# A change to a kernel

A Trainium2 kernel in Tile. Each change is traced through the code before it is run; then its result is given, and at the end why.

## The inputs

From the reference program:

~~~python
D_MODEL = 1024
BATCH = 1
SEQ = 1024
DEPTH = 1
DEC_BATCH = 8
DEC_SEQ = 1
PAST_LEN = 8192
PAGE_SIZE = 128
N_MEM = 256
RWKV_HEAD = 64
RWKV_HEADS = D_MODEL // RWKV_HEAD
RWKV_WIDTH = RWKV_HEADS * RWKV_HEAD
DECAY_LORA = 64
AAA_LORA = 64
GATE_LORA = 128
RWKV_PROJ = 3 * RWKV_WIDTH + DECAY_LORA + AAA_LORA + GATE_LORA
GN_EPS = 64e-5
LRU_WIDTH = D_MODEL
LRU_BLOCKS = 16
LRU_BLOCK = LRU_WIDTH // LRU_BLOCKS
CONV_WIDTH = 4
LRU_C = 8.0
N_BRANCH = 2
PROJ_WIDTH = RWKV_PROJ + 2 * LRU_WIDTH + N_BRANCH * D_MODEL
XA_HEADS = 4
XA_HEAD = D_MODEL // XA_HEADS
D_FF = 2816
DN_ALPHA = (2.0 * DEPTH) ** 0.25
DN_BETA = (8.0 * DEPTH) ** -0.25
LN_EPS = 1e-5
kernel_name = "hybrid_rwkv7_rglru_gated_decoder_step"
F32 = jnp.float32
~~~

The reference program's inputs, by name, type and shape:

~~~text
x_prompt: float32 [1, 1024, 1024]
x_sample: float32 [8, 1, 1024]
mem_prompt: float32 [1, 256, 1024]
cache_mem_k: float32 [1, 8, 256, 4, 256]
cache_mem_v: float32 [1, 8, 256, 4, 256]
state_rwkv: float32 [1, 8, 16, 64, 64]
state_rwkv_shift: float32 [1, 8, 3328]
state_lru: float32 [1, 8, 1024]
state_conv: float32 [1, 8, 3, 1024]
ln_g: float32 [1, 4, 1024]
ln_b: float32 [1, 4, 1024]
ffn1_wi: float32 [1, 1024, 5632]
ffn1_wo: float32 [1, 2816, 1024]
ffn2_wi: float32 [1, 1024, 5632]
ffn2_wo: float32 [1, 2816, 1024]
w_in: float32 [1, 1024, 7424]
shift_mu: float32 [1, 3328]
decay_w0: float32 [1, 1024]
decay_w2: float32 [1, 64, 1024]
aaa_a0: float32 [1, 1024]
aaa_a2: float32 [1, 64, 1024]
gate_g2: float32 [1, 128, 1024]
k_k: float32 [1, 1024]
k_a: float32 [1, 1024]
r_k: float32 [1, 16, 64]
gn_g: float32 [1, 1024]
gn_b: float32 [1, 1024]
conv_w: float32 [1, 4, 1024]
conv_b: float32 [1, 1024]
lru_wr: float32 [1, 16, 64, 64]
lru_br: float32 [1, 1024]
lru_wi: float32 [1, 16, 64, 64]
lru_bi: float32 [1, 1024]
lru_lambda: float32 [1, 1024]
w_mix_out: float32 [1, 1024, 1024]
xa_wq: float32 [1, 1024, 1024]
xa_wk: float32 [1, 1024, 1024]
xa_wv: float32 [1, 1024, 1024]
xa_wo: float32 [1, 1024, 1024]
~~~

## The kernel

This version passes the check below. Parts that the changes do not touch are left out, as marked.

~~~python
import itertools
import math
from contextlib import ExitStack
from types import SimpleNamespace
import concourse.bass as bass
import concourse.tile as tile
from concourse import mybir
from concourse._compat import with_exitstack
F32 = mybir.dt.float32
F32R = mybir.dt.float32r
AF = mybir.ActivationFunctionType
ALU = mybir.AluOpType
PSUM = bass.MemoryType.PSUM
D = 1024
NP = 1024
NS = 8
NT = NP + NS
DFF = 2816
KT = D // 128
# ... lines 20 to 24 left out
CH3 = [(0, 344), (344, 344), (688, 344)]
# ... lines 26 to 63 left out
def more_weights(S, ctx, raw=3, hl=3):
    for seq, nm, n, x in (("rawseq", "wraw", 1, raw), ("hlseq", "whl", 3, hl)):
        xp = ctx.enter_context(S.tc.tile_pool(name="x" + nm, bufs=x))
        S.hlx = xp
        setattr(S, seq, itertools.cycle([xp] * x + [getattr(S, nm)] * n))
def raw_tile(S):
    return next(S.rawseq).tile([128, 2 * HN], F32, tag="raw", name="raw")
def split_half(S, src, nm="w", hp=None, view=lambda t: t, to=None):
    nc = S.nc
    raw = raw_tile(S)[:, :512]
    S.wdma.dma_start(out=view(raw), in_=src)
    if to is None:
        hp = hp or next(S.hlseq)
        to = [hp.tile([128, 512], F32R, tag=nm + x, name=nm + x) for x in "hl"]
    hi, lo = to
    nc.scalar.activation(out=hi, in_=raw, func=AF.Identity)
    nc.vector.tensor_tensor(out=lo, in0=raw, in1=hi.bitcast(F32), op=ALU.subtract)
    return hi, lo
def load_split(S, src, nm="w", hp=None):
    return [split_half(S, src[:, 512 * i:512 * i + 512], nm, hp) for i in range(2)]
def ahead(S, src):
    S.rawseq = itertools.cycle([S.wraw])
    S.ahead = load_split(S, src, hp=S.whl)
# ... lines 87 to 91 left out
    wh, wl = w
    nc.tensor.matmul(ps, wh, xh, start=first, stop=False)
    nc.tensor.matmul(ps, wh, xl, start=False, stop=False)
    nc.tensor.matmul(ps, wl, xh, start=False, stop=last)
def gemm_tile(S, ps, w, xh, xl, c0, n, kt=KT):
# ... lines 97 to 110 left out
def ln_finish(S, st, li, c0, n, final=None, keep=None):
    S.pend.append((c0, c0 + n))
    return ln_stream(S, st, li, c0, n, final, keep)
def ln_stream(S, st, li, c0, n, final, keep):
# ... lines 115 to 129 left out
    for k in range(KT):
        d = acc[:, k, c0:c0 + n]
        nc.vector.tensor_tensor(out=d, in0=d, in1=mu[:, :n], op=ALU.subtract)
        sq.append(S.lnp.tile([128, 344], F32, tag="lnq", name="lnq", bufs=3))
# ... lines 134 to 175 left out
class UpForms:
    def __init__(self, S, ctx):
        self.S = S
        pool = ctx.enter_context(S.tc.tile_pool(name="ft", bufs=1))
        self.T = {i: [pool.tile([128, 4, 2 * HN], F32R, name="T%d%s" % (i, x)) for x in "hl"] for i in (2, 3, 4)}
        self.tmp = ctx.enter_context(S.tc.tile_pool(name="ftt", bufs=2))
    def build(self):
        S = self.S
        nc, acc = S.nc, S.acc
        sub = lambda o, a, b, by=nc.vector: by.tensor_tensor(out=o, in0=a, in1=b, op=ALU.subtract)
        for p in range(2):
            yield from settled(S, 2 * HN * p, 2 * HN)
            N1, N2 = (slice(2 * HN * p + HN * i, 2 * HN * p + HN * i + HN) for i in range(2))
            N = slice(HN * p, HN * p + HN)
            to = lambda i, k: [t[:, k, N] for t in self.T[i]]
# ... lines 191 to 204 left out
        S = self.S
# ... lines 206 to 213 left out
        c0 = 2 * HN * p + HN * c
        return [t[:, r + k, c0:c0 + HN] for t in (self.S.HH, self.S.HL)]
def ffn(S, octx, wi, wo, li, src, pre=(), final=None, keep=None, after=None):
    nc, tc = S.nc, S.tc
    HID = S.dram.tile([JT, 128, NT], F32, name="HID%d" % li)
    with ExitStack() as ctx:
# ... lines 220 to 226 left out
        X = UpForms(S, uctx)
        tmp = pool(uctx, "ftmp", 2)
# ... lines 229 to 255 left out
        def left(j):
# ... lines 257 to 264 left out
            def parts(x):
                hp = next(S.hlseq)
                to = [hp.tile([128, 512], F32R, tag="w" + y, name="w" + y) for y in "hl"]
# ... lines 268 to 323 left out
        hd, wt = {}, {}
        S.hlseq = itertools.cycle([S.whl] * 2 + [S.hlx] * 2)
        def loads(js, to=None):
            for j in js:
                hd[j] = to() if to else (S.HH[:, j % KT, :], S.HL[:, j % KT, :])
                for p in range(2):
                    N = slice(2 * HN * p, 2 * HN * p + 2 * HN)
# ... lines 331 to 336 left out
        S.norms = Norms(S, octx)
        hlast = pool(ctx, "fhl", 3)
        xw = pool(ctx, "fwo", 5)
        S.hlseq = itertools.cycle([S.hlx] * 2 + [xw] * 2 + [S.whl] * 3 + [xw] * 3 + [S.hlx] * 2)
# ... lines 341 to 353 left out
        def down_last(js, ni, st):
            for m in range(KT):
                down_tile(js, m, ni, st)
                yield
        banks = itertools.cycle([ps])
        last = lambda: [hlast.tile([128, NT], F32R, tag="h" + x, name="h" + x) for x in "hl"]
        for g, js in enumerate(groups[:-1]):
            loads(groups[g + 1], last if g + 2 == len(groups) else None)
            for m in range(KT):
                for ni in range(3):
                    down_tile(js, m, ni)
            if 2 <= g < 6:
                for k in (2 * g - 4, 2 * g - 3):
                    for p in range(2):
                        a = S.acc[:, k, 2 * HN * p:2 * HN * p + 2 * HN]
                        x = raw_tile(S)
                        nc.sync.dma_start(out=x, in_=src[k, :, 2 * HN * p:2 * HN * p + 2 * HN])
# ... lines 371 to 374 left out
        for ni in range(3):
            st = SimpleNamespace()
            weave((down_last(groups[-1], ni, st), KT), *pre)
            pre = [(ln_finish(S, st, li, *CH3[ni], final, keep), LN_STEPS)]
    return pre
def setup(ctx, tc, I):
    nc = tc.nc
    S = SimpleNamespace(tc=tc, nc=nc, pend=[])
    S.const = ctx.enter_context(tc.tile_pool(name="const", bufs=1))
    S.hp = ctx.enter_context(tc.tile_pool(name="hp", bufs=1))
    S.wraw = ctx.enter_context(tc.tile_pool(name="wraw", bufs=1))
    S.whl = ctx.enter_context(tc.tile_pool(name="whl", bufs=3))
    S.wdma = nc.sync
    S.dram = ctx.enter_context(tc.tile_pool(name="dram", bufs=1, space=bass.MemoryType.DRAM))
    S.ones_d = S.const.tile([128, 128], F32, name="ones_d")
    nc.vector.memset(S.ones_d, 1.0 / D)
    S.lng = S.const.tile([128, 4, KT], F32, name="lng")
    S.lnb = S.const.tile([128, 4, KT], F32, name="lnb")
    nc.sync.dma_start(out=S.lng, in_=I["ln_g"])
    nc.sync.dma_start(out=S.lnb, in_=I["ln_b"])
    S.mhalf = S.const.tile([128, 8], F32, name="mhalf")
    nc.vector.memset(S.mhalf, -0.5)
    S.ident = S.const.tile([128, 128], F32, name="ident")
    nc.sync.dma_start(out=S.ident, in_=I["cst"][:, 0:128])
    S.HH = S.hp.tile([128, KT, NT], F32R, name="HH")
    S.HL = S.hp.tile([128, KT, NT], F32R, name="HL")
    return S
def load_x(S, xT, c0, n):
    nc = S.nc
    S.pend.append((c0, c0 + n))
    def stream():
        for k in range(KT):
# ... lines 407 to 409 left out
            nc.vector.tensor_tensor(out=S.HL[:, k, c0:c0 + n], in0=a, in1=S.HH[:, k, c0:c0 + n].bitcast(F32),
                                    op=ALU.subtract)
# ... lines 412 to 414 left out
class Norms:
    def __init__(self, S, ctx):
        self.ctx = ctx.enter_context(ExitStack())
        pool = lambda name, **k: self.ctx.enter_context(S.tc.tile_pool(name=name, side="right", **k))
        S.acc = pool("acc", bufs=1).tile([128, KT, NT], F32, name="acc")
        S.lnp = pool("lnp", bufs=1)
        ps = pool("lnps", bufs=2, space=PSUM)
        S.lnps = lambda: ps.tile([128, 512], F32, tag="ln", name="ln")
    def close(self):
# ... lines 424 to 432 stand in the diff
    STT = lambda o, a, s, b, op0, op1: nc.vector.scalar_tensor_tensor(out=o, in0=a, scalar=s, in1=b, op0=op0,
                                                                    op1=op1)
    TSC = lambda o, a, s1, s2, op0, op1: nc.vector.tensor_scalar(out=o, in0=a, scalar1=s1, scalar2=s2, op0=op0,
                                                               **({"op1": op1} if op1 is not None else {}))
    ACT = lambda o, a, f=AF.Identity, **kw: nc.scalar.activation(out=o, in_=a, func=f, **kw)
    half = (slice(0, 64), slice(64, 128))
    with ExitStack() as ctx:
        cp = ctx.enter_context(tc.tile_pool(name="mc", bufs=1))
        dr = ctx.enter_context(tc.tile_pool(name="mdr", bufs=2, space=DRAM))
# ... lines 442 to 444 left out
        psg = lambda n: pst("g", n, 2)
        psi = lambda n: pst("m", n, 1)
        psm = lambda n: pst("m", n, 1)
        pss = lambda n: pst("sc", n, 2)
# ... lines 449 to 454 left out
        for i, t in enumerate((mask, ones1, ones64)):
# ... lines 456 to 459 left out
        V = {nm: vec[:, i, :] for i, nm in enumerate(
            ("w0", "a0", "kk", "ka", "rk", "gng", "gnb", "cb", "br", "bi", "lam", "cw0", "cw1", "cw2", "cw3"))}
# ... lines 462 to 466 left out
        TSC(oka, V["ka"], -0.5, 1.0, ALU.mult, ALU.add)
        hv = {}
        for nm in ("w0", "a0", "ka", "br", "bi"):
            hv[nm] = cp.tile([128, 8], F32, name="h" + nm)
            TSC(hv[nm], V[nm], 0.5, None, ALU.mult, None)
# ... lines 472 to 474 left out
        ACT(sa, V["lam"], AF.Abs)
# ... lines 476 to 478 left out
        TTo(sa, sa, sb, ALU.mult)
        TTo(sb, sa, sa, ALU.mult)
        nc.vector.memset(sd, 1.0 / 17)
        for q in (15, 13, 11, 9, 7, 5, 3, 1):
            TTo(sd, sd, sb, ALU.mult)
            TSC(sd, sd, 1.0 / q, None, ALU.add, None)
        STT(sa, sa, 2.0, sd, ALU.mult, ALU.mult)
        TSC(sb, V["lam"], -1.0, 0.0, ALU.mult, ALU.max)
        TTo(sa, sa, sb, ALU.add)
        TSC(sp8, sa, 4.0, None, ALU.mult, None)
        TSC(nsp8, sa, -4.0, None, ALU.mult, None)
        shs = cp.tile([128, 26, 8], F32, name="shs")
        nc.sync.dma_start(out=shs, in_=I["shift"])
        lst = cp.tile([128, 8, 8], F32, name="lst")
        nc.sync.dma_start(out=lst, in_=I["lru"])
        cst = cp.tile([128, 8, 3, 8], F32, name="cst")
        nc.sync.dma_start(out=cst, in_=I["conv"])
        TTs = [cp.tile([128, 8, 64], F32, name="TT%d" % i) for i in range(2)]
# ... lines 497 to 513 stand in the diff
        def tiles(p):
            return ((p, GR, AF.Identity, 1.0), (8 + p, GK, AF.Identity, 1.0), (16 + p, GV, AF.Identity, 1.0),
                    (26 + p, GL, AF.Identity, 1.0), (34 + p, GE, AF.Gelu_apprx_tanh, 1.0), (50 + p, G1, AF.Tanh, 0.5),
                    (42 + p, G0, AF.Tanh, 0.5))
        def ends(p, early):
            for i in range(3 if early else 0):
                nc.sync.dma_start(out=O["shift"][:, 8 * i + p, :], in_=GD[p][:, i, NP - 1:NT])
            if not early:
# ... lines 522 to 539 stand in the diff
            ep_ = c2.enter_context(tc.tile_pool(name="lorae", bufs=2))
            lps = c2.enter_context(tc.tile_pool(name="lorap", bufs=6, space=PSUM))
            psl = lambda n: lps.tile([128, 512], F32, tag="g", name="g")[:, :n]
            R = [lp.tile([128, 1 + NT], F32, name="LR%d" % i) for i in range(2)]
            X = [lp.tile([128, NT], F32, name="LX%d" % i) for i in range(2)]
            L = [[lp.tile([128, NT], F32R, name="L%s%d" % (x, i)) for x in "HL"] for i in range(2)]
            def low_in(i, w, cs):
                for c0, n in cs:
                    q = psl(n)
                    yield from cols(w, c0, n, q)
                    ACT(R[i][:, 1 + c0:1 + c0 + n], q)
                    ACT(X[i][:, c0:c0 + n], q, scale=omu[:, 24 + i:25 + i])
            def first():
                w = [S.ahead] + [load_split(S, I["w_in"][mt]) for mt in (25, *(x[0] for x in tiles(0)[:2]))]
                for cs in ([c] for c in CH3):
                    for i in range(2):
                        yield from low_in(i, w[i], cs)
                    for i in range(2):
                        yield from project(0, *tiles(0)[i], w[2 + i], cs, psl, lp)
            def low_out():
                for i in range(2):
                    r, x, (xh, xl) = R[i], X[i], L[i]
                    m1 = mu[:, 24 + i:25 + i]
                    nc.vector.memset(r[:, 0:1], 0.0)
                    STT(x[:, 0:NP], r[:, 0:NP], m1, x[:, 0:NP], ALU.mult, ALU.add)
                    STT(x[:, NP:NT], shs[:, 24 + i, :], m1, x[:, NP:NT], ALU.mult, ALU.add)
                    nc.sync.dma_start(out=O["shift"][:, 24 + i, :], in_=r[:, NP:NT + 1])
# ... lines 567 to 571 left out
                    TTo(xl, x, xh.bitcast(F32), ALU.subtract)
                    yield
                    yield
                for p in range(S.npairs):
# ... lines 576 to 580 left out
                    TTo(ll, lw, lh.bitcast(F32), ALU.subtract)
                    for c0, n in CH3:
                        t = ep_.tile([128, 3, 344], F32, tag="t", name="t")[:, :, :n]
                        for i, (P_, x) in enumerate(((half[0], 0), (half[1], 0), (slice(0, 128), 1))):
# ... lines 585 to 593 left out
                        nc.sync.dma_start(out=GD[p][:, GZ:GA + 1, c0:c0 + n], in_=t[:, 0:2])
                        nc.sync.dma_start(out=GD[p][:, GG, c0:c0 + n], in_=t[:, 2])
                        yield
            def rest():
                for p, i in ((0, 2), (1, 0), (1, 1), (1, 2)):
                    x = tiles(p)[i]
                    yield from project(p, *x, load_split(S, I["w_in"][x[0]]), CH3, psl, lp)
                    if i == 2:
                        ends(p, True)
                ready.update((p, i) for p in range(2) for i in range(3))
# ... lines 604 to 616 stand in the diff
        def inv_norm(sq, ob, c, op, q, r, tag, wait=2):
            q = q.rearrange("p (t h) -> p t h", h=2)
            for t in range(2):
                nc.tensor.matmul(q[:, t, :], sq[:, 128 * t:128 * t + 128], ob, start=True, stop=True)
            v = tmp(tag, 4, 2)
            TSC(v, q.rearrange("p t h -> p (t h)"), c, None, op, None)
            nc.gpsimd.tensor_tensor(out=v, in0=v, in1=mhalf[:, 0:4], op=ALU.pow)
            ACT(sq.rearrange("p (g c) -> p g c", c=64), v.unsqueeze(2).to_broadcast([128, 4, 64]))
            for _ in range(wait):
# ... lines 626 to 631 left out
        def stage(U, i):
            p, n, P, st = U.p0 + i, U.n, Ps[U.p0 + i], U.st
            col = lambda t: t[:, p:p + 1]
            c0, w = NCW[n]
            assert all((p, j) in ready for j in range(3))
            R = ta.tile([128, 3, 265], F32, tag="R", name="R", bufs=1)
            if n == 0:
                nc.vector.memset(R[:, :, 0:1], 0.0)
                nc.sync.dma_start(out=R[:, :, 1:1 + w], in_=GD[p][:, 0:3, 0:w])
            else:
                nc.sync.dma_start(out=R[:, :, 0:1 + w], in_=GD[p][:, 0:3, c0 - 1:c0 + w])
            za = ta.tile([128, 2, 264], F32, tag="za", name="za", bufs=1)
            nc.sync.dma_start(out=za[:, :, :w], in_=GD[p][:, GZ:GA + 1, c0:c0 + w])
            xs = []
            for j in range(3):
                x = tmp("x%d" % j)[:, :w]
                mt = 8 * j + p
                ACT(x, R[:, j, 1:1 + w], scale=omu[:, mt:mt + 1])
                STT(x[:, 0:256], R[:, j, 0:256], mu[:, mt:mt + 1], x[:, 0:256], ALU.mult, ALU.add)
                if n == 3:
                    STT(x[:, 256:264], shs[:, mt, :], mu[:, mt:mt + 1], x[:, 256:264], ALU.mult, ALU.add)
                xs.append(x)
                yield
            xr, xk, xv = xs
            sg, a = za[:, 0, :w], za[:, 1, :w]
            ku, s2 = tmp("ku")[:, :w], tmp("s2")[:, :w]
            ACT(ku, xk, scale=col(V["kk"]))
            ACT(s2, ku, AF.Square)
            yield
            rs = yield from inv_norm(s2[:, 0:256], ob1, 1e-24, ALU.max, psm(4), lambda: psm(256), "ivs")
            ept = tmp("ep")
            va = ept[:, :w]
            if n == 3:
                P.sv = t1.tile([128, 6, 8], F32, tag="sv", name="sv", bufs=4)
                P.sg = t1.tile([128, 3, 8], F32, tag="sg", name="sg", bufs=4)
                nc.vector.tensor_copy(out=P.sv[:, 3, :], in_=ku[:, 256:264])
                nc.vector.tensor_copy(out=P.sv[:, 4, :], in_=a[:, 256:264])
            TTo(ku[:, 0:256], ku[:, 0:256], rs, ALU.mult)
            ACT(va, a, scale=col(hv["ka"]), bias=col(oka))
            TTo(xk, xk, va, ALU.mult)
            STT(a[:, 0:256], a[:, 0:256], 1.0, ku[:, 0:256], ALU.add, ALU.mult)
            yield
            STT(s2, xk, col(V["rk"]), xr, ALU.mult, ALU.mult)
# ... lines 675 to 685 stand in the diff
            nc.vector.tensor_tensor_scan(out=cs, data0=rst, data1=sg[:, 0:256], initial=0.0, op0=ALU.mult,
                                         op1=ALU.add)
            cs3 = c3(cs)
            nc.vector.tensor_copy(out=ref[:, 4 * n:4 * n + 4], in_=cs3[:, :, 31])
            TTo(cs3, cs3, ref[:, 4 * n:4 * n + 4].unsqueeze(2).to_broadcast([128, 4, 64]), ALU.subtract)
            nc.vector.tensor_copy(out=dend[:, 4 * n:4 * n + 4], in_=cs3[:, :, 63])
            if n == 3:
                for j, t in ((0, xr), (2, xk), (5, xv)):
                    nc.vector.tensor_copy(out=P.sv[:, j, :], in_=t[:, 256:264])
                ACT(P.sv[:, 1, :], sg[:, 256:264], AF.Exp, scale=-C0)
            yield
            sgm = sg[:, 0:256]
            TTo(sgm, cs, sgm, ALU.subtract)
            ACT(ep, cs, AF.Exp, scale=-C0)
            ACT(cs, cs, AF.Exp, scale=C0)
# ... lines 701 to 703 left out
            BN = ta.tile([128, 4, 3, 64], F32, tag="BN", name="BN")
            STT(AR[:, :, 0, :], c3(ku), -1.0, c3(sgm), ALU.mult, ALU.mult)
            TTo(AR[:, :, 1, :], c3(xr), c3(ep), ALU.mult)
            STT(BN[:, :, 0, :], c3(a), 0.5, c3(cs), ALU.mult, ALU.mult)
            TTo(BN[:, :, 1, :], c3(xk), c3(cs), ALU.mult)
            yield
            nc.gpsimd.tensor_copy(out=BN[64:128, :, 2, :], in_=BN[64:128, :, 0, :])
            SC, BK, QZ = [], [], U.QZ[:, i]
            bn = lambda h, c: BN[half[h], c, h:h + 2, :].rearrange("p x s -> p (x s)")
            q = [pss(512).rearrange("p (c t) -> p c t", t=128) for _ in range(2)]
            for c in range(4):
                for h in range(2):
                    nc.tensor.matmul(q[h][:, c, :], bn(h, c), AR[half[h], c, :, :].rearrange("p x s -> p (x s)"),
                                     start=True, stop=True)
            for h in range(2):
                sc = st.tile([128, 4, 128], F32, tag="SC%d" % h, name="SC%d" % h)
                TTo(sc, q[h], mask.unsqueeze(1).to_broadcast([128, 4, 128]), ALU.mult)
                for b in range(2):
                    r0 = 64 * h + 32 * b
                    nc.sync.dma_start(out=U.D1[b, h, 4 * i:4 * i + 4].rearrange("c s t -> s c t"),
                                      in_=sc[r0:r0 + 32, :, 32 * b:32 * b + 32])
                ACT(U.L21[64 * h:64 * h + 32, 4 * i:4 * i + 4, :], sc[64 * h:64 * h + 32, :, 32:64])
                SC.append(sc)
                yield
            q = [pss(256).rearrange("p (c t) -> p c t", t=64) for _ in range(2)]
            for c in range(4):
                for h in range(2):
                    nc.tensor.transpose(q[h][:, c, :], bn(h, c), ident[half[h], half[h]])
            for h in range(2):
                bk = st.tile([128, 4, 64], F32, tag="BK%d" % h, name="BK%d" % h)
                ACT(bk, q[h])
                BK.append(bk)
# ... lines 736 to 739 left out
            for c2 in range(2):
                for h in range(2):
                    ACT(QZ[half[1 - h], c2::2, h, :], q[half[c2], :, 64 * h:64 * h + 64])
            if n == 0:
                for h in range(2):
                    nc.vector.memset(QZ[half[h], 0, h, :], 0.0)
            U.AR.append(AR)
            U.SC.append(SC)
            U.BK.append(BK)
        def inverse(U):
            TT = U.TT
            iv = ta.tile([128, 32, 32], F32, tag="iv", name="iv")
# ... lines 752 to 754 left out
            tq = ta.tile([128, 8, 32], F32, tag="tq", name="tq")
            pr = ta.tile([128, 256], F32, tag="pr", name="pr")
            nc.sync.dma_start(out=tq, in_=I["cst"][:, 768:1024].rearrange("p (a b) -> p a b", b=32))
            for i in range(1, 32):
# ... lines 759 to 761 left out
                nc.vector.tensor_reduce(out=tq[:, 0:m, i], in_=pv, axis=mybir.AxisListType.X, op=ALU.add)
# ... lines 763 to 768 left out
            TB = ta.tile([128, 4, 32], F32, tag="TB", name="TB")
            for h in range(2):
                for b in range(2):
                    r0 = 64 * h + 32 * b
                    nc.sync.dma_start(out=TT[r0:r0 + 32, :, 32 * b:32 * b + 32], in_=D2[b, h].rearrange("c s i -> s c i"))
                    nc.sync.dma_start(out=TB[r0:r0 + 32], in_=D2[1, h, b::2].rearrange("c s i -> s c i"))
            for _ in range(17):
                yield
            TN = ta.tile([128, 8, 32], F32, tag="TN", name="TN")
            M1 = ta.tile([128, 256], F32, tag="pr", name="M1").rearrange("p (c s) -> p c s", s=64)
            q = psi(256).rearrange("p (c s) -> p c s", s=64)
            for h in range(2):
                B0 = slice(64 * h, 64 * h + 32)
                nc.vector.transpose(out=TN[B0], in_=TT[B0, :, 0:32])
                for c in range(0, 8, 2):
                    nc.tensor.matmul(q[half[h], c // 2, :], U.L21[B0, c:c + 2, :].rearrange("p c t -> p (c t)"),
                                     TN[B0, c:c + 2, :].rearrange("p c s -> p (c s)"), start=True, stop=True)
            yield
            TTo(M1, q, S.bd32.unsqueeze(1).to_broadcast([128, 4, 64]), ALU.mult)
            q = psi(128).rearrange("p (c s) -> p c s", s=32)
            for h in range(2):
                for c in range(4):
                    nc.tensor.matmul(q[half[h], c, :], M1[half[h], c, :], TB[half[h], c, :], start=True, stop=True)
            for h in range(2):
                for b in range(2):
                    r0 = 64 * h + 32 * b
                    ACT(TT[64 * h:64 * h + 32, b::2, 32:64], q[r0:r0 + 32])
            yield
            for i in range(2):
                for h in range(2):
                    ACT(U.SC[i][h][half[h], :, 0:64], U.AR[i][half[h], :, 0, :])
        def branch(p, n, P):
            col = lambda t: t[:, p:p + 1]
            c0, w = NCW[n]
            while (p, G1) not in ready:
                yield
            if n == 0:
                P.wg = ta.tile([128, 2, 128], F32, tag="wg", name="wg", bufs=2)
                nc.sync.dma_start(out=P.wg, in_=I["lruw"][p])
            wg = P.wg
            cb = tmp("cb", 267)
            if n == 0:
                nc.vector.memset(cb[:, 0:3], 0.0)
                nc.sync.dma_start(out=cb[:, 3:3 + w], in_=GD[p][:, GL, 0:w])
            else:
                nc.sync.dma_start(out=cb[:, 0:3 + w], in_=GD[p][:, GL, c0 - 3:c0 + w])
            ge = ta.tile([128, 2, 264], F32, tag="ge", name="ge")[:, :, :w]
            nc.sync.dma_start(out=ge, in_=GD[p][:, GE:G1 + 1, c0:c0 + w])
            xc = tmp("xc")[:, :w]
            ACT(xc, cb[:, 3:3 + w], scale=col(V["cw3"]), bias=col(V["cb"]))
            for j in range(3):
                STT(xc[:, 0:256], cb[:, j:j + 256], col(V["cw%d" % j]), xc[:, 0:256], ALU.mult, ALU.add)
                if n == 3:
                    STT(xc[:, 256:264], cst[:, p, j, :], col(V["cw%d" % j]), xc[:, 256:264], ALU.mult, ALU.add)
            yield
            gr, gi, th = tmp("gr")[:, :w], tmp("gi")[:, :w], tmp("cb", 267)[:, :w]
            for i, (g, b) in enumerate(((gr, "br"), (gi, "bi"))):
                q = psm(w)
                nc.tensor.matmul(q, wg[:, i, :], xc, start=True, stop=True)
                ACT(g, q, AF.Tanh, scale=0.5, bias=col(hv[b]))
                yield
            ACT(th, gr, AF.Tanh, scale=col(sp8), bias=col(sp8))
            ACT(gr, gr, AF.Exp, scale=col(nsp8), bias=col(nsp8))
            yield
            STT(gi, gi, 1.0, xc, ALU.add, ALU.mult)
            ACT(xc, gr, AF.Square)
            STT(th, xc, 1.0, th, ALU.add, ALU.mult)
# ... lines 836 to 844 stand in the diff
            P.hl = tmp("hl", 9, 4)
            if n == 3:
                TTo(hs[:, 256:264], gr[:, 256:264], lst[:, p, :], ALU.mult)
                TTo(hs[:, 256:264], hs[:, 256:264], gi[:, 256:264], ALU.add)
                nc.vector.tensor_copy(out=P.hl, in_=hs[:, 255:264])
                nc.sync.dma_start(out=O["lru"][:, p, :], in_=P.hl)
            else:
                nc.vector.tensor_copy(out=P.hl[:, 0:1], in_=hs[:, 255:256])
                P.hl = P.hl[:, 0:1]
# ... lines 854 to 860 stand in the diff
            ACT(S.HH[:, k, c0:c0 + n], e)
            TTo(S.HL[:, k, c0:c0 + n], e, S.HH[:, k, c0:c0 + n].bitcast(F32), ALU.subtract)
# ... lines 863 to 872 stand in the diff
            nc.tensor.matmul(Y, ones64, ysb, start=True, stop=True)
            TTo(ysb, ysb, Y, ALU.subtract)
            ACT(sq, ysb, AF.Square)
            yield
# ... lines 877 to 890 stand in the diff
            else:
                assert "h" in ready
                direct(p, 256 * n, 256, ysb)
        def chain(U, V):
            n = U.n
            TT = U.TT
            scl = tmp("scl", 8, 2).rearrange("p (i c) -> p i c", c=4)
            TTo(scl, U.dend[:, :, 4 * n:4 * n + 4], U.ref[:, :, 4 * n + 1:4 * n + 5], ALU.add)
            ACT(scl, scl, AF.Exp, scale=-C0)
            Y = pst("y", 512, 2)
            Yc = Y.rearrange("p (i c t) -> p i c t", c=4, t=64)
            both = list(itertools.product(range(2), range(2)))
            for c in range(4):
                QZ, SC, BK, AR = U.QZ, U.SC, U.BK, U.AR
                ch = psc(384).rearrange("p (x i t) -> p x i t", i=2, t=64)
                pw, pu, pz = (ch[:, x] for x in range(3))
                for i, h in both:
                    nc.tensor.matmul(pw[half[h], i], SC[i][h][:, c, 0:64], QZ[:, i, c, h, :], start=i == 0, stop=i == 1)
                wsb = tmp("wsb", 128, 2).rearrange("p (i t) -> p i t", t=64)
                nc.vector.tensor_copy(out=wsb, in_=pw)
                yield
                for i, h in both:
                    nc.tensor.matmul(pu[half[h], i], TT[half[h], 4 * i + c, :], wsb[half[h], i], start=i == 0, stop=i == 1)
                for i, h in both:
                    nc.tensor.matmul(Yc[half[h], i, c, :], QZ[half[h], i, c, h, :], AR[i][half[h], c, 1, :], start=i == 0,
                                     stop=False)
                for i, h in both:
                    nc.tensor.matmul(pz[half[h], i], ident[half[h], half[h]], QZ[half[h], i, c, h, :], start=i == 0,
                                     stop=False)
                nc.vector.tensor_copy(out=QZ[half[0], :, c, 0, :], in_=pu[half[0]])
                ACT(QZ[half[1], :, c, 1, :], pu[half[1]])
                yield
                for i, h in both:
                    nc.tensor.matmul(pz[half[h], i], BK[i][h][:, c, :], QZ[:, i, c, h, :], start=False, stop=i == 1)
                for i, h in both:
                    nc.tensor.matmul(Yc[half[h], i, c, :], QZ[:, i, c, h, :], SC[i][h][:, c, 64:128], start=False,
                                     stop=i == 1)
                if n == 3 and c == 3:
                    sf = tmp("sf", 128).rearrange("p (i t) -> p i t", t=64)
                    dst = [sf[half[h]] for h in range(2)]
                elif c == 3:
                    dst = [V.QZ[half[h], :, 0, h, :] for h in range(2)]
                else:
                    dst = [QZ[half[h], :, c + 1, h, :] for h in range(2)]
                for h in range(2):
                    TTo(dst[h], pz[half[h]], scl[half[h], :, c:c + 1].to_broadcast([64, 2, 64]), ALU.mult)
                if c < 3:
                    yield
            if n == 3:
                for i in range(2):
                    nc.sync.dma_start(out=O["prwkv"][U.p0 + i], in_=sf[:, i])
            yield itertools.chain(*(post(U.p0 + i, n, Y[:, 256 * i:256 * i + 256]) for i in range(2))), 14
        def samples_a(p, P):
            sv, sg = P.sv, P.sg
            nc.sync.dma_start(out=sg[:, 1, :], in_=GD[p][:, GG, NP:NT])
            v = tmp("v8", 8, 4, t1)
            ACT(v, sv[:, 3, :], AF.Square)
# ... lines 948 to 953 left out
            TTo(sv[:, 3, :], sv[:, 3, :], v, ALU.mult)
            STT(sv[:, 4, :], sv[:, 4, :], 1.0, sv[:, 3, :], ALU.add, ALU.mult)
            q = psm(128)[0:40]
            nc.tensor.transpose(q, sv[:, 0:5, :].rearrange("p j b -> p (j b)"), ident)
            s = tmp("gsq", 256)[0:40, 0:128]
            ACT(s, q)
            P.T3 = dr.tile([40, 128], F32, tag="T3", name="T3")
            nc.sync.dma_start(out=P.T3, in_=s)
        def samples_b(p, P):
            y, T3 = tmp("y8", 8, 4, t1), P.T3
            P.y8 = y
            sv = P.sv
# ... lines 966 to 1000 stand in the diff
            e0 = tmp("e0", 8, 4, t1)
            nc.sync.dma_start(out=e0, in_=GD[p][:, G0, NP:NT])
            while len(P.lm) < 4:
                yield
            v = tmp("w8", 8, 4, t1)
            q = psm(8)
            nc.tensor.matmul(q, ones64, y, start=True, stop=True)
            TTo(y, y, q, ALU.subtract)
            ACT(v, y, AF.Square)
# ... lines 1010 to 1013 left out
            nc.gpsimd.tensor_tensor(out=v, in0=v, in1=mhalf, op=ALU.pow)
            STT(sg[:, 1, :], e0, 1.0, sg[:, 1, :], ALU.add, ALU.mult)
            yield
            yield
            STT(y, y, col(V["gng"]), v, ALU.mult, ALU.mult)
            STT(y, y, col(V["gnb"]), sg[:, 0, :], ALU.add, ALU.add)
            STT(y, y, 0.5, sg[:, 1, :], ALU.mult, ALU.mult)
            STT(y, sg[:, 2, :], 0.5, y, ALU.mult, ALU.add)
            if p < S.npairs - 2:
                nc.sync.dma_start(out=MG[p, :, NP:NT], in_=y)
# ... lines 1024 to 1033 stand in the diff
                                      256 * j < c0 + n):
                            yield
                        e = tmp("ev", 344, 2)[:, :n]
                        nc.sync.dma_start(out=e, in_=MG[k, :, c0:c0 + n])
# ... lines 1038 to 1044 stand in the diff
        def out_last(n, w, st_, tags=(("g", 2),)):
            c0, n = NCW[n]
            tags = itertools.cycle(tags)
            nc.sync.dma_start(out=S.acc[:, :, c0:c0 + n], in_=HD[:, :, c0:c0 + n].rearrange("m p c -> p m c"))
            for m in range(KT):
                tag, bufs = next(tags)
                q = pst(tag, n, bufs)
                for i in range(2):
                    k = KT - 2 + i
                    mm3(nc, q, wblock(w[i], m), S.HH[:, k, c0:c0 + n], S.HL[:, k, c0:c0 + n], i == 0, i == 1)
# ... lines 1055 to 1058 left out
                STT(a, q, 1.0 / ALPHA, a, ALU.mult, ALU.add)
                ln_stat_step(S, st_, m, c0, n)
                yield
        S.bd32 = cp.tile([128, 64], F32, name="bd32")
        nc.sync.dma_start(out=S.bd32, in_=I["cst"][:, 1024:1088])
        Ps = []
        units = []
        def stage_unit(t):
            g, n = divmod(t, 4)
            U = SimpleNamespace(p0=2 * g, n=n, TT=TTs[t % 2], AR=[], SC=[], BK=[])
            if n == 0:
# ... lines 1070 to 1076 stand in the diff
            U.QZ = U.st.tile([128, 2, 4, 2, 64], F32, tag="QZ", name="QZ", bufs=bufs)
            U.L21 = ta.tile([128, 8, 32], F32, tag="L21", name="L21", bufs=2)
            U.D1 = dr.tile([2, 2, 8, 32, 32], F32, tag="D1", name="D1")
            units.append(U)
            for i in range(2):
                yield from stage(U, i)
            for i in range(2 if n == 3 else 0):
                yield from samples_a(U.p0 + i, Ps[U.p0 + i])
        def branches(ts):
            for t in ts:
                for i in range(2):
                    p = 2 * (t // 4) + i
                    yield from branch(p, t % 4, Ps[p])
        def part(g, n):
            yield from itertools.islice(g, n)
        def pairs_of(f, g):
# ... lines 1093 to 1099 stand in the diff
        for t in range(nu):
            g, n = divmod(t, 4)
            s = [(chain(units[t - 1], units[t]), 13)] if t else []
            s.append((inverse(units[t]), 52))
            if t + 1 < nu:
                s.append((stage_unit(t + 1), 40 if n == 2 else 34))
            to = nu if t == nu - 1 else t
            if to > nbr:
# ... lines 1108 to 1121 stand in the diff
                         view=lambda t: t.rearrange("p (m c) -> p m c", c=128)) for i in range(2)]
             for k in (KT - 2, KT - 1)]
        sts = [SimpleNamespace() for _ in NCW]
        norm = lambda n: (ln_finish(S, sts[n], 1, *NCW[n]), LN_STEPS)
        def early():
            for n in range(2):
                yield from out_last(n, w, sts[n])
                yield norm(n)
        kps = ctx.enter_context(tc.tile_pool(name="kps", bufs=1, space=PSUM))
        mem = memory_kv(S, ctx, I, O, lambda n: kps.tile([128, 512], F32, tag="kv", name="kv")[:, :n])
        weave((chain(units[-1], None), 45), (early(), 43), (part(mem, 35), 20))
# ... lines 1133 to 1138 left out
def memory_kv(S, ctx, I, O, psg):
    nc, tc = S.nc, S.tc
    S.KD = S.dram.tile([8, 128, 256], F32, name="KD")
    S.VD = S.dram.tile([2, 128, 1024], F32, name="VD")
    pool = ctx.enter_context(tc.tile_pool(name="kp", bufs=2))
    mp = ctx.enter_context(tc.tile_pool(name="kmp", bufs=1))
    mh, ml = (mp.tile([128, KT, 256], F32R, name=nm) for nm in ("memh", "meml"))
    for k in range(KT):
        t = pool.tile([128, 256], F32, tag="mi", name="mi")
        nc.sync.dma_start(out=t, in_=I["memT"][128 * k:128 * k + 128, :])
        nc.scalar.activation(out=mh[:, k], in_=t, func=AF.Identity)
        nc.vector.tensor_tensor(out=ml[:, k], in0=t, in1=mh[:, k].bitcast(F32), op=ALU.subtract)
        if k % 2:
            yield
    for m in range(8):
        w = load_split(S, I["wk"][m])
        q = psg(256)
        for k in range(KT):
            mm3(nc, q, wblock(w, k), mh[:, k], ml[:, k], k == 0, k == KT - 1)
            if k == 3:
                yield
        t = pool.tile([128, 256], F32, tag="mi", name="mo")
# ... lines 1161 to 1164 left out
    for c in range(4):
        q = psg(512).rearrange("p (t c) -> p t c", c=256)
        for kp in range(4):
            wh, wl = split_half(S, I["wv"][4 * c + kp])
            for k, t in itertools.product(range(2), range(2)):
                T, C = slice(128 * t, 128 * t + 128), slice(256 * k, 256 * k + 256)
                k = 2 * kp + k
                mm3(nc, q[:, t], (mh[:, k, T], ml[:, k, T]), wh[:, C], wl[:, C], k == 0 and t == 0, k == KT - 1 and t == 1)
            yield
        for i in range(2):
            t = pool.tile([128, 256], F32, tag="mi", name="vo")
            nc.scalar.activation(out=t, in_=q[:, i], func=AF.Identity)
            for to in (S.VD, O["mv"]):
                nc.sync.dma_start(out=to[i, :, 256 * c:256 * c + 256], in_=t)
        yield
def attention(S, I, li, pre, after, keep):
    nc, tc = S.nc, S.tc
    SCL = 1.0 / 16.0
    with ExitStack() as ctx:
        ps = ctx.enter_context(tc.tile_pool(name="aps", bufs=1, space=PSUM))
        more_weights(S, ctx, 1, 5)
        op = ctx.enter_context(tc.tile_pool(name="ao", bufs=5))
        qp = ctx.enter_context(tc.tile_pool(name="aq", bufs=4))
        dr = ctx.enter_context(tc.tile_pool(name="adr", bufs=2, space=bass.MemoryType.DRAM))
        kv = ctx.enter_context(tc.tile_pool(name="akv", bufs=2))
        t1 = ctx.enter_context(tc.tile_pool(name="at", bufs=1))
# ... lines 1191 to 1193 left out
        def split(h, l, src):
            nc.scalar.activation(out=h, in_=src, func=AF.Identity)
# ... lines 1196 to 1199 left out
        def softmax(s, np_, tag):
# ... lines 1201 to 1204 left out
            sm = t1.tile([128, 1], F32, tag="sm" + tag, name="sm", bufs=4)[0:np_]
# ... lines 1206 to 1233 left out
        def attend(h):
            (kh, vh), (kl, vl) = ((t[:, 0], t[:, 1]) for t in KV[h])
            for n in range(4):
                qh, ql = Q[h][n]
                ph, pl = (t1.tile([128, 2, 256], F32R, tag=x, name=x) for x in ("ph", "pl"))
                ps_ = []
                for t in range(2):
                    T = slice(128 * t, 128 * t + 128)
# ... lines 1242 to 1247 left out
                for t in range(2):
                    T = slice(128 * t, 128 * t + 128)
# ... lines 1250 to 1297 left out
        def down(hs, n, w, st=None, tags=(("g", 2),)):
# ... lines 1299 to 1352 left out
    S = setup(ctx, tc, I)
# ... lines 1354 to 1356 left out
    S.npairs = 8
    nc.sync.dma_start(out=O["conv2"], in_=I["conv"][:, :, 1:3, :])
    S.norms = Norms(S, ctx)
# ... lines 1360 to 1378 left out
    I = {}
# ... lines 1380 to 1384 left out
    I["w_in"] = mtiles(inp["w_in"][0])
    I["w_mix"] = mtiles(inp["w_mix_out"][0])
# ... lines 1387 to 1424 left out
def _unlayout(o):
# ... lines 1426 to 1436 left out
    sc = np.concatenate([c2, cv[3:][:, None]], 1)[None]
# ... lines 1438 to 1447 left out
    I = {k[3:-5]: nc.dram_tensor(k, v.shape, _mybir.dt.from_np(v.dtype), kind="ExternalInput").ap()
         for k, v in arrays.items()}
# ... lines 1450 to 1455 left out
~~~

## The check

Each version is built for the chip and then run in the instruction-level simulator with its race detector on. The run must end, and the outputs must be finite and agree with the reference within bounds. A version can fail by a data race, a semaphore race, a deadlock, NaN or inf, wrong values, a read of memory that it has not written, or a refusal by the build. The simulator fills memory that was never written with NaN and refuses most reads of bytes that still belong to an earlier tile. Tile gives a tile its slot at its first write; tiles of one tag take their slots in the order in which the code first writes them, while other ready work may be reordered; a deadlock over slots is found when the kernel is built.

## Change 1, to the kernel above

~~~diff
--- before.py
+++ after.py
@@ -424,9 +424,9 @@
         self.ctx.close()
 NCW = [(0, 256), (256, 256), (512, 256), (768, 264)]
 DRAM = bass.MemoryType.DRAM
-GR, GK, GV, GZ, GA, GL, GE, G1, G0, GG = range(10)
+GR, GK, GV, GZ, GA, GL, GE, G1, G0, GG, GB, GM = range(12)
 FILL = [42] * 11 + [37] * 5
-LATE = ("ev", "ref", "dend", "scl", "sm", "wsb", "sf", "ysb", "gsq", "ivc", "bv", "lm")
+LATE = ("ev", "ref", "dend", "scl", "sm", "wsb", "sf", "ysb", "gsq", "ivc", "lm")
 def mixer(octx, S, I, O, MG, HD, pre):
     nc, tc = S.nc, S.tc
     TTo = lambda o, a, b, op: nc.vector.tensor_tensor(out=o, in0=a, in1=b, op=op)
@@ -497,17 +497,19 @@
         for t in TTs:
             nc.gpsimd.memset(t, 0.0)
         FD = S.dram.tile([8, 128, NT], F32, name="FD")
-        GD = [S.dram.tile([128, 10, NT], F32, name="GD%d" % p) for p in range(8)]
+        GD = [S.dram.tile([128, 12, NT], F32, name="GD%d" % p) for p in range(8)]
         def cols(w, c0, n, q, kt=KT):
             yield from settled(S, c0, n)
             for k in range(kt):
                 mm3(nc, q, wblock(w, k), S.HH[:, k, c0:c0 + n], S.HL[:, k, c0:c0 + n], k == 0, k == kt - 1)
                 if k % 2:
                     yield
-        def project(p, mt, gi, func, sc, w, cs, psg, pool):
+        def project(p, mt, gi, func, sc, w, cs, psg, pool, then=None):
             for c0, n in cs:
                 q = psg(n)
                 yield from cols(w, c0, n, q)
+                if then:
+                    then()
                 e = pool.tile([128, 344], F32, tag="ev", name="ev", bufs=2)[:, :n]
                 ACT(e, q, func, scale=sc)
                 nc.sync.dma_start(out=GD[p][:, gi, c0:c0 + n], in_=e)
@@ -522,18 +524,26 @@
                 nc.sync.dma_start(out=O["conv"][:, p, :], in_=GD[p][:, GL, NP - 3:NT])
         ready = set()
         def gemms():
+            todo = []
             for g in range(S.npairs // 2):
-                ps_ = (2 * g, 2 * g + 1)
-                for xs, early in (((0, 1, 2), True), ((3, 4, 5), False), ((6,), False)):
-                    if g or not early:
-                        for p in ps_:
-                            for x in (tiles(p)[i] for i in xs):
-                                yield from project(p, *x, load_split(S, I["w_in"][x[0]]), CH3, psg, t1)
-                                ready.add((p, x[1]))
-                            if 6 not in xs:
-                                ends(p, early)
+                for xs in ((0, 1, 2), (3, 4, 5), (6,)):
+                    if g or xs[0]:
+                        todo += [(p, tiles(p)[i], i) for p in (2 * g, 2 * g + 1) for i in xs]
+            src = [I["w_in"][x[0]] for _, x, _ in todo] + [I["w_mix"][m] for m in range(KT)]
+            W = [[] for _ in src]
+            queue = itertools.chain(((W[j], x[:, 512 * i:512 * i + 512]) for j, x in enumerate(src) for i in range(2)))
+            def load():
+                for to, x in itertools.islice(queue, 1):
+                    to.append(split_half(S, x))
+            load()
+            load()
+            for j, (p, x, i) in enumerate(todo):
+                yield from project(p, *x, W[j], CH3, psg, t1, load)
+                ready.add((p, x[1]))
+                if i in (2, 5):
+                    ends(p, i == 2)
             ready.add("h")
-            yield from out_proj()
+            yield from out_proj(W[len(todo):], load)
         with ExitStack() as c2:
             more_weights(S, c2, 3, 6)
             lp = c2.enter_context(tc.tile_pool(name="lora", bufs=1))
@@ -604,13 +614,14 @@
             weave((first(), 31), *pre)
             weave((low_out(), 29), (rest(), 49))
         S.norms.close()
-        S.rawseq, S.hlseq = itertools.cycle([S.wraw]), itertools.cycle([S.whl])
         pools.update(dict.fromkeys(("g", "ch", "y"), ctx.enter_context(tc.tile_pool(name="mps", bufs=1, space=PSUM))))
         st0 = ctx.enter_context(tc.tile_pool(name="mst", bufs=2))
         t1 = ctx.enter_context(tc.tile_pool(name="mt", bufs=1))
         actx = ctx.enter_context(ExitStack())
         stages = itertools.cycle([(st0, 1)] + [(actx.enter_context(tc.tile_pool(name="msa", bufs=4)), 2)] * 2)
         ta = actx.enter_context(tc.tile_pool(name="ma", bufs=1))
+        S.rawseq = itertools.cycle([S.wraw])
+        S.hlseq = itertools.cycle([S.whl] * 3 + [actx.enter_context(tc.tile_pool(name="mwhl", bufs=1))])
         pools.update(dict.fromkeys(("i", "m", "sc"), actx.enter_context(tc.tile_pool(name="mpa", bufs=1, space=PSUM))))
         def tmp(tag, n=264, bufs=1, pool=None):
             return (pool or (t1 if tag in LATE else ta)).tile([128, n], F32, tag=tag, name=tag, bufs=bufs)
@@ -675,11 +686,11 @@
             yield
             pb = psm(w)
             nc.tensor.matmul(pb, ones1, s2, start=True, stop=True)
-            bv = tmp("bv", 256, 8)
+            bv = tmp("bv", 256, 2)
             TTo(bv, xv[:, 0:256], pb[:, 0:256], ALU.mult)
+            nc.sync.dma_start(out=GD[p][:, GB, c0:c0 + 256], in_=bv)
             if n == 3:
                 TTo(P.sg[:, 0, :], xv[:, 256:264], pb[:, 256:264], ALU.mult)
-            P.bv.append(bv)
             yield
             cs, ep = tmp("cs")[:, :256], ept[:, :256]
             ref, dend = U.ref[:, i], U.dend[:, i]
@@ -836,9 +847,7 @@
             ACT(th, th, AF.Sqrt)
             yield
             STT(gi, gi, 0.5, th, ALU.mult, ALU.mult)
-            S.lm_live += 1
-            assert S.lm_live <= 4
-            hs = tmp("lm", 264, 4)
+            hs = tmp("lm", 264, 2)
             nc.vector.tensor_tensor_scan(out=hs[:, 0:256], data0=gr[:, 0:256], data1=gi[:, 0:256],
                                          initial=0.0 if n == 0 else P.hl, op0=ALU.mult, op1=ALU.add)
             yield
@@ -854,7 +863,8 @@
             hs = hs[:, :w]
             TTo(hs, hs, ge[:, 0], ALU.mult)
             STT(hs, ge[:, 1], 1.0, hs, ALU.add, ALU.mult)
-            P.lm.append(hs)
+            nc.sync.dma_start(out=GD[p][:, GM, c0:c0 + 256], in_=hs[:, 0:256])
+            P.lm.append(n)
             if n == 3:
                 nc.vector.tensor_copy(out=P.sg[:, 2, :], in_=hs[:, 256:264])
         def direct(k, c0, n, e):
@@ -863,10 +873,10 @@
         def post(p, n, Y):
             col = lambda t: t[:, p:p + 1]
             c0, P = NCW[n][0], Ps[p]
-            while (p, G0) not in ready:
-                yield
-            tg = t1.tile([128, 2, 256], F32, tag="tg", name="tg")
-            nc.sync.dma_start(out=tg, in_=GD[p][:, G0:GG + 1, c0:c0 + 256])
+            while (p, G0) not in ready or n not in P.lm:
+                yield
+            tg = t1.tile([128, 4, 256], F32, tag="tg", name="tg")
+            nc.sync.dma_start(out=tg, in_=GD[p][:, G0:GM + 1, c0:c0 + 256])
             ysb, sq = tmp("ysb", 256, 1), tmp("gsq", 256)
             ACT(ysb, Y)
             yield
@@ -877,14 +887,11 @@
             rs = yield from inv_norm(sq, ob64, GN_EPS, ALU.add, Y[:, 0:4], lambda: Y, "ivc", 1)
             STT(ysb, ysb, col(V["gng"]), rs, ALU.mult, ALU.mult)
             yield
-            STT(ysb, ysb, col(V["gnb"]), P.bv[n][:, 0:256], ALU.add, ALU.add)
+            STT(ysb, ysb, col(V["gnb"]), tg[:, 2], ALU.add, ALU.add)
             STT(tg[:, 0], tg[:, 0], 1.0, tg[:, 1], ALU.add, ALU.mult)
             yield
-            while len(P.lm) <= n:
-                yield
             STT(ysb, ysb, 0.5, tg[:, 0], ALU.mult, ALU.mult)
-            STT(ysb, P.lm[n][:, 0:256], 0.5, ysb, ALU.mult, ALU.add)
-            S.lm_live -= 1
+            STT(ysb, tg[:, 3], 0.5, ysb, ALU.mult, ALU.add)
             if p < S.npairs - 2:
                 nc.sync.dma_start(out=MG[p, :, 256 * n:256 * n + 256], in_=ysb)
                 ready.add(("mg", p, n))
@@ -966,35 +973,37 @@
             b8 = lambda t: t.unsqueeze(2).to_broadcast([128, 4, 64])
             for b0 in (0, 4):
                 B = slice(b0, b0 + 4)
-                s_, t_ = (ta.tile([128, 4, 64], F32, tag=x, name=x) for x in ("ws", "wt"))
+                s_ = ta.tile([128, 4, 64], F32, tag="ws", name="ws")
                 nc.sync.dma_start(out=s_, in_=I["srwkv"][p].rearrange("p (b k) -> p b k", k=64)[:, B])
                 def row(j):
+                    t = ta.tile([128, 4, 64], F32, tag="wt", name="wt", bufs=2)
                     for h in range(2):
-                        nc.sync.dma_start(out=t_[half[h]], in_=T3[8 * j + b0:8 * j + b0 + 4, 64 * h:64 * h + 64].unsqueeze(
+                        nc.sync.dma_start(out=t[half[h]], in_=T3[8 * j + b0:8 * j + b0 + 4, 64 * h:64 * h + 64].unsqueeze(
                             0).to_broadcast([64, 4, 64]))
-                    return t_
+                    return t
                 yb = y[:, B]
-                row(3)
-                yield
-                TTo(t_, s_, t_, ALU.mult)
-                nc.vector.tensor_reduce(out=yb, in_=t_, axis=mybir.AxisListType.X, op=ALU.add)
+                r3 = row(3)
+                r1 = row(1)
+                yield
+                yield
+                TTo(r3, s_, r3, ALU.mult)
+                nc.vector.tensor_reduce(out=yb, in_=r3, axis=mybir.AxisListType.X, op=ALU.add)
+                r4 = row(4)
                 TSC(yb, yb, 0.5, None, ALU.mult, None)
-                row(1)
-                yield
-                TTo(s_, s_, t_, ALU.mult)
-                row(4)
-                yield
-                TTo(t_, t_, b8(yb), ALU.mult)
-                TTo(s_, s_, t_, ALU.subtract)
-                row(2)
-                yield
-                TTo(t_, t_, b8(sv[:, 5, B]), ALU.mult)
-                TTo(s_, s_, t_, ALU.add)
+                TTo(s_, s_, r1, ALU.mult)
+                r2 = row(2)
+                yield
+                yield
+                TTo(r4, r4, b8(yb), ALU.mult)
+                TTo(s_, s_, r4, ALU.subtract)
+                r0 = row(0)
+                TTo(r2, r2, b8(sv[:, 5, B]), ALU.mult)
+                TTo(s_, s_, r2, ALU.add)
                 nc.sync.dma_start(out=O["srwkv"][p].rearrange("p (b k) -> p b k", k=64)[:, B], in_=s_)
-                row(0)
-                yield
-                TTo(t_, s_, t_, ALU.mult)
-                nc.vector.tensor_reduce(out=yb, in_=t_, axis=mybir.AxisListType.X, op=ALU.add)
+                yield
+                yield
+                TTo(r0, s_, r0, ALU.mult)
+                nc.vector.tensor_reduce(out=yb, in_=r0, axis=mybir.AxisListType.X, op=ALU.add)
         def samples_c(p, P):
             col = lambda t: t[:, p:p + 1]
             y, sg = P.y8, P.sg
@@ -1024,10 +1033,9 @@
                 ready.add(("mg", p, 4))
             else:
                 direct(p, NP, NS, y)
-        def out_proj():
+        def out_proj(W, load):
             kt = KT - 2
             for m in range(KT):
-                w_ = load_split(S, I["w_mix"][m])
                 for c0, n in CH3:
                     for k in range(kt) if m == 0 else ():
                         while not all(("mg", k, j) in ready for j in range(5) if c0 < (NT if j == 4 else 256 * j + 256) and
@@ -1038,7 +1046,8 @@
                         direct(k, c0, n, e)
                         yield
                     q = psg(n)
-                    yield from cols(w_, c0, n, q, kt)
+                    yield from cols(W[m], c0, n, q, kt)
+                    load()
                     e = tmp("ev", 344, 2)[:, :n]
                     ACT(e, q, scale=1.0 / ALPHA)
                     nc.sync.dma_start(out=FD[m, :, c0:c0 + n], in_=e)
@@ -1070,7 +1079,7 @@
                 U.ref = tmp("ref", 34, 2).rearrange("p (i c) -> p i c", i=2)
                 U.dend = tmp("dend", 32, 2).rearrange("p (i c) -> p i c", i=2)
                 nc.vector.memset(U.ref[:, :, 16:17], 0.0)
-                Ps.extend(SimpleNamespace(bv=[], lm=[]) for _ in range(2))
+                Ps.extend(SimpleNamespace(lm=[]) for _ in range(2))
             else:
                 U.ref, U.dend = units[-1].ref, units[-1].dend
             U.st, bufs = next(stages)
@@ -1093,7 +1102,7 @@
             for i in range(2):
                 yield from f(2 * g + i, Ps[2 * g + i])
         nu = 2 * S.npairs
-        nbr = S.lm_live = 0
+        nbr = 0
         late_steps = []
         fill = gemms()
         rounds(13, [(stage_unit(0), 34), (part(fill, 42), 42)], late_steps, True)
@@ -1108,14 +1117,17 @@
                 s.append((branches(range(nbr, to)), 12 * (to - nbr)))
                 nbr = to
             if n == 3:
-                s.append((pairs_of(samples_b, g), 21))
-            elif n == 1 and g:
+                s.append((samples_b(2 * g, Ps[2 * g]), 13))
+            if (n == 0 and t) or t == nu - 1:
+                s.append((samples_b(2 * ((t - 1) // 4) + 1, Ps[2 * ((t - 1) // 4) + 1]), 13))
+            if n == 1 and g:
                 s.append((pairs_of(samples_c, g - 1), 10))
             s.append((part(fill, FILL[t]) if t < nu - 1 else fill, FILL[t]))
             rounds(13, s, late_steps, t < nu - 1)
         weave(pairs_of(samples_c, S.npairs // 2 - 1))
         actx.close()
         S.norms = Norms(S, octx)
+        more_weights(S, ctx, 2, 1)
         wp = ctx.enter_context(tc.tile_pool(name="wmix", bufs=4))
         fp = ctx.enter_context(tc.tile_pool(name="fmix", bufs=2))
         w = [[split_half(S, I["w_mix"][4 * i:4 * i + 4, :, 128 * k:128 * k + 128].rearrange("m p c -> p m c"), hp=wp,
~~~

### Trace

1. The diff, hunk by hunk.
- Constants: GB=10 and GM=11 are added; "bv" leaves LATE, so its pool becomes `ta`.
- GD tiles grow to 12 planes; `project` gains a `then` call.
- `gemms`: flat `todo`, lists `W`, and `load()`, which splits one half weight per call.
- Pools: `mwhl` (1 buf) is opened in `actx`; hlseq is whl x3 then mwhl.
- `stage`: bv goes to 2 bufs and is stored to GD plane GB.
- `branch`: "lm" goes to 2 bufs and is stored to plane GM; P.lm holds n.
- `post`: waits on P.lm first; tg has 4 planes.
- `samples_b`: "wt" has 2 bufs, rows are fetched early, and "ws" stays in `ta`.
- `out_proj` takes W and load; Ps loses bv; `nbr` alone is reset.
- The round loop splits samples_b into separate entries; `more_weights(S, ctx, 2, 1)` comes after `actx.close()`.

2. Planes. `tg` reads `GD[p][:, G0:GM + 1, c0:c0 + 256]`, planes 8, 9, 10 and 11, so tg[:, 2] is GB and tg[:, 3] is GM. For n=3 the columns are 768 to 1023. The stage writes GB at c0:c0+256 before its chain is traced. The branch writes GM before `P.lm.append(n)`. G0 is covered by `ready`, and GG by the `low_out` stores. The DMA that reads them follows these writes in the trace, and the DRAM tile dependencies carry the waits. The first read finds written bytes.

3. "lm" with two slots. The readers of hs are the P.hl copy, the GM store and the P.sg copy, all inside the same branch call. Nothing in `post` holds a slot now. `samples_c` still tests `len(P.lm) < 4`, and four appends satisfy it.

4. `gemms` contents. For g=0, xs (0,1,2) is skipped because xs[0] is 0. That gives 8 entries, and the other three groups give 14 each, so todo has 50 entries. W has 58 lists and 116 halves. `itertools.chain` over one generator yields its pairs. Two loads fill W[0]. Project j then adds three, so before project 1 there are 5 halves against 4 needed, and the margin only grows. `ends(p, i == 2)` falls after i=2 and i=5, the same calls as before.

5. Does loading 3 halves per project against 2 consumed lock the weight slots? Half h uses slot h mod 4. Half 6 is traced after chunk 2 of project 1 and wants half 2's slot, whose last reader is chunk 3 of project 1. That chunk needs halves 2 and 3, already written, and no later half. In a middle trip, j=20, half 62 waits for half 58, read by project 29, which needs halves 58 and 59, both earlier. The wait always points to earlier halves. The raw, wh and wl tags all follow one order, and the blocked load leaves the evictions free to be scheduled past it. No cycle arises here.

6. Space. t1 changes by bv -8192, lm -2112 and tg +2048, together -8256 bytes. While actx is open, bv +2048, mwhl +4096 and wt +1024 add 7168, net -1088. After actx, xwraw 4096 and xwhl 4096 add 8192, net -64. The growth is paid for.

7. After `actx.close()`, every project and `out_proj` has been traced, since the last round takes the whole `fill`. `more_weights` replaces both cycles, so mwhl is not used again by `memory_kv`.

8. `samples_b` alone. The wt order is r3, r1, r4, r2, r0 over two slots. r4 is taken after the reduction of r3, r2 after the product with r1, and r0 after the last use of r4. The next b0 takes r3' after r2's use, and r1' in the slot of r0, whose reduction has been traced. `s_` takes the single ws slot again after r0's product. One generator by itself rotates cleanly.

9. Which rounds run it? nu=16. At t=3: `samples_b(0)`. At t=4: index 2*(3//4)+1=1. At t=8 and t=12: 3 and 5. At t=15, n is 3, so `samples_b(2 * g, ...)` gives p=6, and `t == nu - 1` also holds, giving 2*(14//4)+1=7. Both are appended as separate entries with count 13 in one `rounds(13, ...)` call. Previously `pairs_of` ran one after the other.

10. Can two of them share the `ta` tags while interleaved? The body of `rounds` is left out, but its entries carry step counts for running side by side, and both carry 13. Call them A (p=6) and B (p=7). A's first step traces A.ws, A.r3 and A.r1. B's first step traces B.ws, B.r3 and B.r1, before A reaches `r4 = row(4)` two yields later. Tag ws has one slot and tag wt has two.

11. Follow the slots. A.r3 and A.r1 take both wt slots. B.r3 takes A.r3's slot after A's reduction, and B.r1 takes A.r1's after `TTo(s_, s_, r1, ALU.mult)`. A.r4 is next in the wt order and needs B.r3 or B.r1 released. B.r3 is released only after `TTo(r3, s_, r3, ALU.mult)` with B's s_, and B.r1 only after its product with the same s_. B's s_ is in ws and needs A.ws released. A.ws is last read by `TTo(r0, s_, r0, ALU.mult)`, which comes after the products with A.r4 and A.r2. The cycle is A.r4, B.r3/B.r1, B.ws, A.ws, A.r4.

12. Could reordering break it? First writes within wt follow the code's order, so A.r4 cannot overtake B.r3 and B.r1. These row writes are DMAs with no dependency on B.ws, so they do take the slots. A later start of B, anywhere before A's last rows, leaves the same hold. Only running A to its end before B starts would avoid it, and the separate entries do not express that.

13. `samples_c` at n=1 follows the odd p's samples_b in the round before, and its y8 is set at entry. The next group's samples_a comes at round 4g+6, after both readers of T3.

14. Weighing: GB/GM, the weight queue and the space all close. The paired samples_b in round 15 form a slot cycle that the builder's scheduling would meet before any run. The remaining doubt is the unseen body of `rounds`. The forecast is a deadlock over the ws and wt slots.

Verdict before the run: it deadlocks (chance of passing: 13 in 100).

### Result

The version deadlocked.

~~~text
DeadlockException: Deadlock detected!
Tile ws_24391 (needed by I-24392, InstDMACopy from kernel.py::977) is waiting for a slot of tag 'ws' (without tag= or offset=, a tile's tag is its name) of pool 'ma' (bufs=1); all of that tag's slots are held by ws_24382.
Tile wt_24499 (needed by I-24500, InstDMACopy from kernel.py::981) is waiting for a slot of tag 'wt' (without tag= or offset=, a tile's tag is its name) of pool 'ma' (bufs=2); all of that tag's slots are held by wt_24393, wt_24396.
Tile g_25374 (needed by I-25375, InstMatmult from kernel.py::93) is waiting for a slot of tag 'g' (without tag= or offset=, a tile's tag is its name) of pool 'mps' (bufs=2); all of that tag's slots are held by g_25308, g_25351.
Tile f_25381 (needed by I-25382, InstDMACopy from kernel.py::1066) is waiting for a slot of tag 'f' (without tag= or offset=, a tile's tag is its name) of pool 'fmix' (bufs=2); all of that tag's slots are held by f_25315, f_25358.
Tile mi_25386 (needed by I-25387, InstDMACopy from kernel.py::1160) is waiting for a slot of tag 'mi' (without tag= or offset=, a tile's tag is its name) of pool 'kp' (bufs=2); all of that tag's slots are held by mi_25329, mi_25333.
Tile raw_25861 (needed by I-25862, InstDMACopy from kernel.py::74) is waiting for a slot of tag 'raw' (without tag= or offset=, a tile's tag is its name) of pool 'wraw' (bufs=1); all of that tag's slots are held by raw_25781.
Tile raw_25933 (needed by I-25934, InstDMACopy from kernel.py::74) is waiting for a slot of tag 'raw' (without tag= or offset=, a tile's tag is its name) of pool 'xwraw' (bufs=2); all of that tag's slots are held by raw_25787, raw_25855.
Tile wh_25783 (needed by I-25785, InstActivation from kernel.py::79) is waiting for a slot of tag 'wh' (without tag= or offset=, a tile's tag is its name) of pool 'xwhl' (bufs=1); all of that tag's slots are held by wh_25541.
[cut]
~~~

## Trying a fix

Steps 10 and 11 found this fault. The second generator's `ws_24391` waits for the first's `ws_24382`; `wt_24499`, the first's `r4`, waits for `wt_24393` and `wt_24396`, the second's `r3` and `r1`. The round `t == nu - 1` must run p=6 before p=7.

~~~diff
--- before.py
+++ after.py
@@ -1118,6 +1118,6 @@
                 nbr = to
             if n == 3:
-                s.append((samples_b(2 * g, Ps[2 * g]), 13))
-            if (n == 0 and t) or t == nu - 1:
+                s.append((pairs_of(samples_b, g), 25) if t == nu - 1 else (samples_b(2 * g, Ps[2 * g]), 13))
+            if n == 0 and t:
                 s.append((samples_b(2 * ((t - 1) // 4) + 1, Ps[2 * ((t - 1) // 4) + 1]), 13))
             if n == 1 and g:
~~~

One generator now traces all rows of p=6 before those of p=7, so each `ws` and `wt` slot waits only for uses traced earlier. Each `samples_b` has 12 yields, so the pair takes 25 steps. No slot is added and the space stays as it was. The earlier rounds are unchanged. The left-out body of `rounds` and the cut tail of the message could still hide a second fault, though the other waits look downstream. Chance of passing: 84 in 100.

The patched version passed the check.

The run confirms that the cycle is gone; the patched version was not run on a chip. The patch cures the fault for the check. It gives up the overlap of p=6 and p=7 in the last round and keeps the rest of the change. The cause's "must run p=6 before p=7" is too strong: a second `ws` slot would also break this cycle, at 1024 bytes more, though no run tested it.

## Why change 1 failed

The rule that decides the case is in the stated check: tiles of one tag are first written in the order in which the code writes them, so the first generator's later row cannot overtake the second's early rows. Before the change, `pairs_of(samples_b, g)` ran one p after the other, which protected the single `ws` slot in every round.

On a chip. The build stops while the instructions are being ordered, so no program exists and nothing reaches a chip.

On a chip. The build stops while the instructions are being ordered, so no program exists and nothing reaches a chip.

The trace in hindsight. The forecast was right, and steps 9 to 11 decided it.

Step 4 is false in "the margin only grows". The queue holds 116 halves, so 2 + 3*38 exhausts it after 38 projects. Before project 38 the surplus over need is 116 - 78 = 38, and it then shrinks to zero by the last `out_proj` block. Nothing runs short.

Step 3 lists too few readers of `hs`: the products that update `hs` in place, such as `TTo(hs, hs, ge[:, 0], ALU.mult)`, also read it. They are in the same branch call, so its conclusion stands.

Step 6 counts `xwraw` as 4096 bytes, which takes a raw tile as 512 columns. The tile is `[128, 2 * HN]`, and two windows of `2 * HN` columns have to cover NT = 1032, so `2 * HN` is very likely 516 (the line that sets HN is left out). Before any padding of tiles, that makes 4128 bytes for two slots and a net of -32 rather than -64. The patched version, which has the same pools, was built, so the space does suffice.

Step 12 says that "Only running A to its end before B starts would avoid it". A second `ws` slot would also let B's products run and free the rows that A.r4 waits for.

Steps 10 and 12 rested on the left-out body of `rounds`. The ids, with B's tiles directly after A's first rows, settle that doubt.

To carry over. When a change splits a sequential pair of generators into separately woven entries, list every round in which two can be live, including the last, and trace their shared tags in interleaved first-write order.
